# A change to a kernel

A Trainium2 kernel in raw Bass. Each change is traced through the code before it is run; then its result is given, and at the end why.

## The inputs

From the reference program:

~~~python
D_MODEL = 1024
BATCH = 1
SEQ = 256
DEPTH = 2
N_MEM = 256
RMS_EPS = 1e-6
N_SUBNORMS = 6
ML_HEADS = 4
ML_QK_DIM = D_MODEL // 2 // ML_HEADS
ML_V_DIM = D_MODEL // ML_HEADS
ML_CHUNK = 64
ML_GATE_CAP = 15.0
ML_IN_WIDTH = 2 * ML_HEADS * ML_QK_DIM + 2 * D_MODEL + 2 * ML_HEADS
SB_HEADS = 16
SB_HEAD_DIM = D_MODEL // SB_HEADS
SB_BLOCK = 128
XA_HEADS = 4
XA_HEAD_DIM = D_MODEL // XA_HEADS
D_FF = -(-8 * D_MODEL // (3 * 256)) * 256
N_ML_LAYERS = (DEPTH + 1) // 2
N_SB_LAYERS = DEPTH // 2
DEPTH_2 = 1
CHUNK = 64
Q_BLOCK = 128
EPS = 1e-6
HG_HEADS = 4
HG_DK = 128
HG_DV = 128
HG_WIDTH = HG_HEADS * HG_DK
FOX_HEADS = 8
FOX_DH = 64
FOX_WIDTH = FOX_HEADS * FOX_DH
MEM_HEADS = 4
MEM_DH = 128
MEM_WIDTH = MEM_HEADS * MEM_DH
N_BRANCH = 3
D_FF_2 = 2816
CONV_W = 3
IN_SPLITS = (HG_WIDTH, HG_WIDTH, HG_WIDTH, HG_WIDTH,
             FOX_WIDTH, FOX_WIDTH, FOX_WIDTH, FOX_HEADS,
             MEM_WIDTH, N_BRANCH * D_MODEL)
_drawn_inputs = setup_inputs
def setup_inputs(seed=0):
    out = dict(first_inputs(seed))
    for name, value in second_inputs(seed + 1).items():
        if name != "x":
            out[name + "_2"] = value
    return out
def setup_inputs(seed=0):
    import zlib
    import numpy as np
    out = dict(_drawn_inputs(seed))
    spreads = {}
    factors = {'ml_head_gain': 2.983,
     'mem_2': 2.677,
     'norm_mix_g_2': 8.0,
     'norm_mem_g_2': 8.0,
     'hgrn_lb_logits_2': 8.0,
     'hgrn_norm_g_2': 8.0,
     'fox_f_bias_2': 8.0,
     'fox_q_norm_g_2': 8.0,
     'fox_k_norm_g_2': 8.0,
     'mem_q_norm_g_2': 8.0,
     'mem_k_norm_g_2': 8.0,
     'norm_ffn_g_2': 8.0,
     'ffn_conv_b_2': 27.442}
    for name, (base, spread) in spreads.items():
        noise = np.random.default_rng([zlib.crc32(name.encode()), seed]).standard_normal(out[name].shape)
        drawn = base * np.exp(spread * noise) if base else spread * noise
        out[name] = __import__('jax').numpy.asarray(drawn.astype(out[name].dtype))
    for name, factor in factors.items():
        out[name] = (out[name] * factor).astype(out[name].dtype)
    return out
~~~

## The kernel

This version passes the check below. Parts that the changes do not touch are left out, as marked.

~~~python
from contextlib import ExitStack
import concourse.bass as bass
from concourse import mybir
ALU = mybir.AluOpType
ACT = mybir.ActivationFunctionType
AX = mybir.AxisListType
F32 = mybir.dt.float32
BF16 = mybir.dt.bfloat16
F32R = mybir.dt.float32r
U8 = mybir.dt.uint8
EPS = 1e-6
BIG = -1.0e30
D = 1024
NT = 2
FF = 2816
FT = FF // 128
NJ = FT // 2
NRAW = 3
NSP = 4
NAMES = """
K_act K_dve V_act V_dve act_step constants dve_step f_act f_cols f_conv f_first f_gate f_hi f_lo f_prod
f_tap2 f_up fb_in fx_e fx_m fx_p fx_pa fx_pd fx_s fx_t fx_v g1_in g2_in g3_in gains gains_T gate gb_in h_A
h_A01m h_cp h_d h_e h_f h_m1 h_m2 h_n h_o h_q h_r h_sq h_z half_sq heads_T heads_a heads_d heads_n hg_act
hn_r hn_sq hn_ss ho_r ho_sq ho_ss m2_act m2_dve mT_T mT_hi mT_lo m_T m_hi m_lo m_r m_sq m_x mem0_in0 mem0_in1
mem1_in0 mem1_in1 mg mg0 ml_act ml_cols ml_dec ml_dve ml_hs ml_log ml_num ml_og ml_p ml_qk ml_z mlv_act
mlv_dve mo_add mt n_T n_hi n_lo n_r n_sq n_x out pa_m pa_r pa_sq pool_step resid row_in0 row_in1 row_in2
row_in3 row_in4 row_in5 sb_a sb_hi sb_k sb_ln sb_lo sb_q sb_sp sb_v sb_w sb_z sbv_act sbv_dve tm_first w_hi
w_lo w_raw0 w_raw1 w_raw2 w_used x_in0 x_in1 xe xm xo xo_hi xp xq xs xt xv xw ya_hi ya_lo yb_hi yb_lo z_T
# ... lines 29 to 35 stand in the diff
        ("lb_e", 1)),
        "m2_act": (("mk_act", 1), ("mv_act", 1), ("h_ln", 1), ("hi_act", 1), ("fq_act", 1), ("fk_act", 1), ("f_ln",
        1), ("h_A01", 1), ("fv_act", 1), ("mq_act", 1)),
        "m2_dve": (("mk_dve", 1), ("mv_dve", 1), ("h_k", 1), ("h_G", 1), ("hi_dve", 1), ("fq_dve", 1), ("fk_dve", 1),
        ("f_u", 1), ("f_min", 1), ("f_c", 1), ("f_ng", 1), ("fv_dve", 1), ("f_gq", 1), ("f_cc", 1), ("mq_dve", 1)),
        "heads_T": (("ya_T", 4), ("fqT_T", 4), ("fkT_T", 4), ("mkT_T", 4), ("mqT_T", 4)),
        "heads_a": (("fqT_a", 2), ("fkT_a", 2), ("mkT_a", 2), ("mqT_a", 2)),
        "heads_d": (("fqT_d", 2), ("fkT_d", 2), ("mkT_d", 2), ("mqT_d", 2)),
        "heads_n": (("fq_n", 2), ("fk_n", 2), ("mq_n", 2), ("mk_n", 2)),
}
class Piece:
    def __init__(self, n, of, raw, hi, lo):
        self.n, self.of, self.raw, self.hi, self.lo = n, of, raw, hi, lo
class Chunk:
    def __init__(self, n, src, view, pieces, tm_no, cut):
        self.n, self.src, self.view, self.pieces, self.tm_no, self.cut = n, src, view, pieces, tm_no, cut
        self.end = pieces[-1].n + 1
class Rows:
    def __init__(self, h, l, sem, need):
        self.h, self.l, self.sem, self.need, self.met = h, l, sem, need, 0
class Tiles:
    def __init__(self, tiles):
        self.tiles = tiles
    def __getitem__(self, i):
        return self.tiles[i[1]][:, i[2]]
def build_program(nc, I, out):
    ctx = ExitStack()
    with ctx:
        def sb(name, shape, dt=F32):
            return ctx.enter_context(nc.sbuf_tensor(name, shape, dt))
        ps = ctx.enter_context(nc.psum_tensor("ps", [128, 8, 512], F32))
        raw = sb("raw", [128, NRAW, 2048])
        whi = sb("whi", [128, NSP, 1024], F32R)
        wlo = sb("wlo", [128, NSP, 1024], F32R)
        xr = sb("xr", [128, NT, D])
        xn = sb("xn", [128, NT, D])
        RR = sb("RR", [128, 11264], F32R)
        Kx = sb("Kx", [128, 8, 256])
        Vx = sb("Vx", [128, NT, D])
        grow = sb("grow", [128, 4, D])
        ident = sb("ident", [128, 128])
        identb = sb("identb", [128, 128], BF16)
        mInc = sb("mInc", [128, 128], BF16)
        mStr = sb("mStr", [128, 128], BF16)
# ... lines 80 to 90 stand in the diff
        def reg(off, n):
            return ar[:, off:off + n]
        def rr(off, k):
            return RR[:, off:off + 256 * k].rearrange("p (k t) -> p k t", t=256)
        taken = [0]
        def stat(n):
            o = taken[0]
            taken[0] += n
            return st[:, o:o + n]
        def stats(n):
            return [(stat(n), stat(n), stat(n)) for _ in range(NT)]
# ... lines 102 to 107 stand in the diff
        def heads(x, n):
            return x.rearrange("p (h d) -> p h d", h=n)
        def two(x):
            return x.rearrange("p (a c) -> p a c", a=2)
        x2 = I["x"].rearrange("o (t p) d -> p (o t) d", p=128)
        m1 = I["mem"].rearrange("o (t p) d -> p (o t) d", p=128)
        m2 = I["mem_2"].rearrange("o (t p) d -> p (o t) d", p=128)
        o2 = out.rearrange("o (t p) d -> p (o t) d", p=128)
        def gain1(l, i):
            return gcol[:, l * 48 + i * 8:l * 48 + i * 8 + 8]
        def gain2(r, n=8):
            return gcol[:, 96 + r:96 + r + n]
        def taps(j, k):
            return gcol[:, 149 + 22 * j + k:150 + 22 * j + k]
        C = {}
        order = []
        pieces = []
        def chunk(name, src, cut):
            n = len(order)
            cols, kt = src.shape[1], src.shape[0] // 128
            view = raw[:, n % NRAW, 0:kt * cols].rearrange("p (k c) -> p k c", c=cols)
# ... lines 129 to 220 left out
        S = {}
        for name in NAMES.split():
            S[name] = ctx.enter_context(nc.semaphore(name))
        before = {}
        for name, steps in SHARED.items():
            n = 0
            for what, times in steps:
                S[what], before[what] = S[name], n
                n += times
        def at(name, n):
            return S[name], before.get(name, 0) + n
        n_st = [stats(1) for _ in range(8)]
        half_sq = [(stat(1), stat(1)) for _ in range(NT)]
        m_st = [stats(1) for _ in range(2)]
        pa_st = [stats(1) for _ in range(6)]
        h_st, ho_st = stats(4), stats(4)
        hn_st = [stats(n) for n in (8, 8, 4, 4)]
        xa_st = [[(stat(2), stat(2), stat(2), stat(2)) for _ in range(4)] for _ in range(3)]
        fx_st = [(stat(8), stat(8), stat(8)) for _ in range(2)]
        junk, b15, acol, emc, fcc, gq8 = stat(8), stat(2), stat(16), stat(16), stat(16), stat(1)
        den_st = [(stat(4), stat(4), stat(4)) for _ in range(NT)]
        lb_mx, lb_e, lb_sum, lb, oml = stat(4), stat(8), stat(4), stat(4), stat(4)
        q3 = reg(0, 1024).rearrange("p (h t) -> p h t", h=4)
        k3 = reg(1024, 1024).rearrange("p (h t) -> p h t", h=4)
        V4 = reg(2048, 2064).rearrange("p (t h d) -> p t h d", t=2, h=4)
        DP = reg(4112, 1536).rearrange("p (h c) -> p h c", h=4)
# ... lines 247 to 253 stand in the diff
        f_tmp = [reg(512 * i, 512) for i in range(2)]
        f_prod = [reg(1024 + 512 * i, 512) for i in range(2)]
        f_sum = [reg(2048 + 512 * i, 512) for i in range(2)]
        qT = reg(0, 2048).rearrange("p (k t) -> p k t", k=8)
        kT = reg(2048, 2048).rearrange("p (k t) -> p k t", k=8)
        Vs = reg(4096, 2048).rearrange("p (t d) -> p t d", t=2)
        Sp = [reg(6144 + 768 * i, 768).rearrange("p (h c) -> p h c", h=2) for i in range(3)]
        Aw = [reg(8448 + 768 * i, 768).rearrange("p (h c) -> p h c", h=2) for i in range(2)]
        Oh2 = [r[:, 0:2, :] for r in Hr] + [XTh[:, 6:8, :]]
        Ol2 = [r[:, 2:4, :] for r in Hr] + [XTl[:, 6:8, :]]
        mk = Vx[:, 0, :].rearrange("p (t d) -> p t d", t=2)
        mv = Vx[:, 1, :].rearrange("p (t d) -> p t d", t=2)
        hq, hf, hk, hG = (reg(1024 * i, 1024).rearrange("p (h t) -> p h t", h=4) for i in range(4))
        KQ = [reg(4096, 1024), reg(1024, 1024)]
        Am = reg(5120, 1024).rearrange("p (g t) -> p g t", g=8)
        A01 = reg(6144, 512).rearrange("p (h t) -> p h t", h=4)
        hi = reg(6656, 1024).rearrange("p (t d) -> p t d", t=2)
        hg = reg(7680, 1024).rearrange("p (t d) -> p t d", t=2)
        fq, fk, fv, mq = (reg(8704 + 1024 * i, 1024).rearrange("p (t d) -> p t d", t=2) for i in range(4))
        fl, fc = reg(12800, 256)[0:8, :], fcr[:, :]
# ... lines 274 to 294 left out
        def tensor_program(pe):
# ... lines 296 to 352 left out
            def turn(src, nk, sem, need, banks, done, own=False):
                for t in range(NT):
                    pe.wait_ge(*at(sem, need[t]))
                    for k in range(nk):
                        b, half = (banks[k], 0) if own else half_bank(k, banks)
                        m = pe.transpose(ps[:, b, 256 * half + 128 * t:256 * half + 128 * t + 128],
                                         src[:, t, 128 * k:128 * k + 128], ident[:, :])
# ... lines 360 to 379 left out
            def weights(l, h):
# ... lines 381 to 383 left out
                for m in range(2):
                    for t in range(NT):
                        o = 256 * m + 128 * t
                        s = pe.transpose(ps[:, 6, o:o + 128], P_of[l][h % 3][:, t, 128 * m:128 * m + 128], ident[:, :])
# ... lines 388 to 467 left out
                down(NJ - 2)
                down(NJ - 1)
            pe.wait_ge(S["g1_in"], 16)
            pe.wait_ge(*at("ident", 1))
            pe.transpose(ps[:, 6, 0:96], grows[0:96, 0, :], ident[0:96, 0:96]).then_inc(S["gains_T"], 1)
            X = norm_rows(0)
            pe.wait_ge(S["n_lo"], 3)
            fm("mlq0", X, 0)
            fm("mlq1", X, 1)
            gate_rows("mlg", X, 2, 4, 2)
            fm("mlk0", X, 3)
            pe.wait_ge(*at("mlq0", 1))
            fm("mlk1", X, 0)
            pe.wait_ge(*at("mlq1", 1))
            tm("mlv0a", X, 0, 8, (1, 2), ("ml_fg", 1))
            tm("mlv0b", X, 4, 8, (1, 2))
            pe.wait_ge(*at("ml_a", 1))
            pe.wait_ge(*at("ml_d", 1))
            for t in range(NT):
                pe.transpose(ps[:, 4, 8 * t:8 * t + 4], av[:, 128 * t:128 * t + 128], ident[0:4, 0:4])
# ... lines 488 to 493 stand in the diff
                b = 4 + h
                if h == 0:
                    pe.wait_ge(*at("mlk0", 1))
                    tm_tile("mlv1a", X, 0, 8, 3, 0)
# ... lines 498 to 506 stand in the diff
            pe.wait_ge(S["ml_dec"], 4)
            pe.wait_ge(S["g2_in"], 13 * 16)
            pe.transpose(ps[:, 6, 0:53], grows[0:53, 1, :], ident[0:53, 0:53]).then_inc(S["gains_T"], 1)
            tm_tile("mlv1b", X, 4, 8, 3, 0)
            pe.wait_ge(S["gains"], 2)
            mem_rows(0, 0)
            tm_tile("mlv1b", X, 4, 8, 0, 1)
            pe.wait_ge(S["m_lo"], 4)
            for h in range(4):
                b = 4 + h
                pe.matmul(ps[:, b, 0:256], k3[:, h, 0:128], q3[:, h, :], start=True, stop=True)
                pe.matmul(ps[:, b, 256:384], k3[:, h, 128:256], q3[:, h, 128:256], start=True, stop=True).then_inc(S["ml_qk"], 1)
            pe.wait_ge(S["mlv_act"], 1)
            tm("mlo0a", X, 0, 8, (1, 2), ("mlv_dve", 1))
            pe.wait_ge(S["ml_p"], 4)
            mem_rows(0, 1)
            tm("mlo0b", X, 4, 8, (1, 2))
            pe.wait_ge(S["mlv_act"], 2)
            tm("mlo1a", X, 0, 8, (3, 0), ("mlv_dve", 2))
            tm("mlo1b", X, 4, 8, (3, 0))
            M = Rows(memTh, memTl, S["m_lo"], [k + 1 for k in range(8)])
            pe.wait_ge(S["m_lo"], 8)
            pe.wait_ge(*at("v_ones", 1))
# ... lines 530 to 574 left out
            def sb_scores(p):
                for h in range(2):
                    o = ps[:, 4 + 2 * (p % 2) + h, :]
                    r = slice(64 * h, 64 * h + 64)
                    pe.matmul(o[:, 0:128], identb[:, :], mStr[:, :], start=True, stop=False, skip_group_check=True)
                    pe.matmul(o[:, 256:384], identb[:, :], mStr[:, :], start=False, stop=False, skip_group_check=True)
                    pe.matmul(o[:, 0:256], kT[r, p, 0:128], qT[r, p, :], start=False, stop=False, skip_group_check=True)
                    m = pe.matmul(o[:, 256:384], kT[r, p, 128:256], qT[r, p, 128:256], start=False, stop=False,
                                  skip_group_check=True)
                m.then_inc(S["sb_z"], 1)
            def sb_weights(p):
                pe.wait_ge(S["sb_sp"], p + 1)
                for h in range(2):
                    o = ps[:, 4 + 2 * (p % 2) + h, :]
                    s = Sp[p % 3][:, h, :]
                    pe.matmul(o[:, 0:256], triN[:, :], s[:, 0:256], start=False, stop=False, skip_group_check=True)
                    pe.matmul(o[:, 128:256], onesN[:, :], s[:, 256:384], start=False, stop=False, skip_group_check=True)
                    m = pe.matmul(o[:, 256:384], triN[:, :], s[:, 256:384], start=False, stop=True, skip_group_check=True)
                m.then_inc(S["sb_w"], 1)
            def sb_values(p):
                c = 256 * (p % 2)
                pe.wait_ge(S["sb_a"], p + 1)
                for h in range(2):
                    o = ps[64 * h:64 * h + 64, 3, :]
                    d = 128 * p + 64 * h
                    pe.matmul(o[:, c:c + 256], Vs[:, 0, d:d + 64], Aw[p % 2][:, h, 0:256], start=True, stop=False,
                              skip_group_check=True)
                    m = pe.matmul(o[:, c + 128:c + 256], Vs[:, 1, d:d + 64], Aw[p % 2][:, h, 256:384], start=False,
                                  stop=True, skip_group_check=True)
                m.then_inc(S["sb_v"], 1)
            for i in range(10):
                if i == 0:
# ... lines 607 to 612 left out
                    pe.wait_ge(*at("ones", 3))
# ... lines 614 to 663 left out
            pe.transpose(ps[:, 4, 0:88], grows[0:88, 2, :], ident[0:88, 0:88]).then_inc(S["gains_T"], 1)
# ... lines 665 to 749 left out
                    if t == 0:
                        m = pe.matmul(o, Am[:, 2 * h, :], hi[:, 0, 128 * h:128 * h + 128], start=True, stop=True)
                    else:
                        if h == 0:
                            pe.wait_ge(*at("h_A01", 1))
                        pe.matmul(o, A01[:, h, :], hi[:, 0, 128 * h:128 * h + 128], start=True, stop=False)
                        m = pe.matmul(o, Am[:, 2 * h + 1, :], hi[:, 1, 128 * h:128 * h + 128], start=False, stop=True)
                m.then_inc(S["h_o"], 1)
            tm("fvb", X, 4, 8, (1, 2))
            turn(hg, 4, "h_z", (1, 2), (4, 5), "ya_T")
            pe.wait_ge(S["h_n"], 2)
            turn(fq, 4, "fq_n", (1, 2), (6, 7), "fqT_T")
            pe.wait_ge(*at("f_c", 1))
            pe.wait_ge(*at("fk_act", 1))
            for t in range(NT):
                m = pe.transpose(ps[:, 3, 8 * t:8 * t + 8], fc[:, 128 * t:128 * t + 128], ident[0:8, 0:8])
            m.then_inc(S["f_cols"], 1)
            pe.wait_ge(*at("f_u", 1))
            tm("mqa", X, 0, 8, (0, 1), ("fv_dve", 1))
            pe.wait_ge(S["ya_lo"], 4)
            turn(fk, 4, "fk_n", (1, 2), (4, 5), "fkT_T")
# ... lines 771 to 781 stand in the diff
                              skip_group_check=True)
                if h4 == 3:
                    m.then_inc(S["fx_s"], 1)
            def fox_weights(g):
                pe.wait_ge(S["fx_p"], 2 * g + 2)
                for h4 in range(4):
                    for i in range(3):
                        m = pe.transpose(ps[:, 4 + h4, 128 * i:128 * i + 128], Pf[:, h4, 128 * i:128 * i + 128], ident[:, :])
                    m.then_inc(S["fx_t"], 1)
            def fox_values(g):
                pe.wait_ge(S["fx_pa"], 2 * g + 2)
                pe.wait_ge(S["fx_pd"], 2 * g + 2)
                for h4 in range(4):
                    h, c = 4 * g + h4, 256 * (h4 // 2)
                    o = ps[64 * (h % 2):64 * (h % 2) + 64, 4, :]
                    pe.matmul(o[:, c:c + 256], fv[:, 0, 64 * h:64 * h + 64], PTf[:, h4, 0:256], start=True, stop=False,
                              skip_group_check=True)
                    m = pe.matmul(o[:, c + 128:c + 256], fv[:, 1, 64 * h:64 * h + 64], PTf[:, h4, 256:384], start=False,
                                  stop=True, skip_group_check=True)
                m.then_inc(S["fx_v"], 1)
            tm_tile("mqb", X, 4, 8, 0, 0)
            pe.wait_ge(*at("f_ng", 1))
# ... lines 804 to 893 left out
        def scalar_program(act):
# ... lines 895 to 907 left out
            def step(i):
                own[0] += 1
                i.then_inc(S["act_step"], 1)
                return own[0]
# ... lines 912 to 1010 left out
            act.wait_ge(*at("mhalf", 1))
            step(act.activation(junk, mhalf[:, :], ACT.Square))
# ... lines 1013 to 1024 left out
            act.activation(ig, ps[0:4, 2, 0:256], ACT.Tanh, bias=b15[0:4, 0:1], scale=1.0 / 15.0).then_inc(S["ml_ig"], 1)
            act.activation(fg, ps[0:4, 2, 256:512], ACT.Tanh, bias=b15[0:4, 1:2], scale=1.0 / 15.0).then_inc(S["ml_fg"], 1)
            act.wait_ge(*at("ml_fg", 1))
            act.wait_ge(S["act_step"], step(act.activation(fg, fg, ACT.Exp, scale=-15.0)))
            act.activation(fg, fg, ACT.Ln, bias=1.0).then_inc(S["ml_lf"], 1)
# ... lines 1030 to 1116 left out
            for i in range(10):
# ... lines 1118 to 1141 left out
                if i < 8:
                    b, s = 4 + 2 * (i % 2), Sp[i % 3]
                    act.wait_ge(S["sb_z"], i + 1)
                    act.wait_ge(S["act_step"], step(act.activation(s, ps[:, b:b + 2, 0:384], ACT.Abs)))
                    act.wait_ge(S["act_step"], step(act.activation(s, s, ACT.Exp, scale=-1.0)))
# ... lines 1147 to 1229 left out
            act.wait_ge(S["act_step"], step(act.activation(fc, fc, ACT.Exp)))
            act.activation(fc, fc, ACT.Ln, bias=1.0).then_inc(S["f_ln"], 1)
# ... lines 1232 to 1334 left out
        def vector_program(dve):
            made = [0]
            own = [0]
            def lo_to(n):
                while made[0] < min(n, len(pieces)):
                    p = pieces[made[0]]
                    dve.wait_ge(S["w_hi"], p.n + 1)
                    dve.tensor_tensor(p.lo, p.raw, p.hi.bitcast(F32), ALU.subtract).then_inc(S["w_lo"], 1)
# ... lines 1343 to 1345 left out
            def step(i):
                own[0] += 1
                i.then_inc(S["dve_step"], 1)
                return own[0]
# ... lines 1350 to 1353 left out
            def normed(no):
                for t in range(NT):
                    dve.wait_ge(S["n_r"], 2 * no + t + 1)
                    dve.tensor_scalar(xn[:, t, :], xr[:, t, :], n_st[no][t][2], None, ALU.mult).then_inc(S["n_x"], 1)
            def mem_normed(i):
                for t in range(NT):
                    dve.wait_ge(S["m_r"], 2 * i + t + 1)
                    dve.tensor_scalar(mem_n[i][:, t, :], mem_tm[:, t, :], m_st[i][t][2], None, ALU.mult).then_inc(S["m_x"], 1)
            def rest(h, l, bank, half, g, sem, need, done):
                dve.wait_ge(*at(sem, need))
                dve.scalar_tensor_tensor(l, ps[:, bank, 256 * half:256 * half + 256], g, h.bitcast(F32), ALU.mult,
                                         ALU.subtract).then_inc(S[done], 1)
# ... lines 1366 to 1374 left out
            def post_add(i):
                for t in range(NT):
                    dve.wait_ge(S["pa_sq"], 2 * i + t + 1)
                    dve.wait_ge(S[f"row_in{i}"], 16)
                    dve.tensor_tensor(heads(xn[:, t, :], 2), ps[:, 2 * t:2 * t + 2, :], heads(grow[:, i % 4, :], 2),
                                      ALU.mult).then_inc(S["pa_m"], 1)
                    dve.wait_ge(S["pa_m"], 2 * i + t + 1)
                    dve.wait_ge(S["pa_r"], 2 * i + t + 1)
                    dve.scalar_tensor_tensor(xr[:, t, :], xn[:, t, :], pa_st[i][t][2], xr[:, t, :], ALU.mult,
                                             ALU.add).then_inc(S["resid"], 1)
            def plain_add(first, second):
                for t in range(NT):
                    dve.wait_ge(S[(first, second)[t][0]], (first, second)[t][1])
                    dve.tensor_tensor(heads(xr[:, t, :], 2), heads(xr[:, t, :], 2), ps[:, 2 * t:2 * t + 2, :],
                                      ALU.add).then_inc(S["resid"], 1)
# ... lines 1390 to 1395 left out
            def soft(l, h, scale):
# ... lines 1397 to 1399 left out
                dve.wait_ge(S["dve_step"], step(dve.tensor_reduce(nm, two(ps[:, 4 + h % 2, :]), AX.X, ALU.max, negate=True)))
                dve.tensor_scalar(ns, nm, scale, None, ALU.mult).then_inc(S["xm"], 1)
                dve.wait_ge(S["xe"], 4 * l + h + 1)
                dve.wait_ge(S["dve_step"], step(dve.reciprocal(ri, sm)))
                dve.tensor_tensor(P, P, ri.unsqueeze(2).to_broadcast([128, 2, 256]), ALU.mult).then_inc(S["xp"], 1)
            def outputs(l, h, nk, dh, dl):
                dve.wait_ge(S["xo_hi"], 4 * l + h + 1)
                dve.tensor_tensor(dl[:, h * nk:h * nk + nk, :].rearrange("p a t -> p (a t)"), ps[:, 7, 0:256 * nk],
                                  dh[:, h * nk:h * nk + nk, :].rearrange("p a t -> p (a t)").bitcast(F32),
                                  ALU.subtract).then_inc(S["xo"], 1)
# ... lines 1410 to 1423 left out
            def feed_forward(f):
                for j in range(NJ):
# ... lines 1426 to 1428 left out
                    dve.tensor_reduce(two(f_sum[j % 2]), ps[:, 4:6, :].rearrange("p b (a t) -> p b t a", a=2), AX.X, ALU.add).then_inc(S["f_gate"], 1)
                    if f == 2:
                        a4, tmp = two(f_sum[j % 2]), two(f_tmp[j % 2])
                        dve.wait_ge(S["f_tap2"], j + 1)
                        for i in range(2):
                            k = 2 * j + i
                            dve.wait_ge(S["dve_step"], step(dve.scalar_tensor_tensor(
                                tmp[:, i, 1:256], a4[:, i, 0:255], taps(1, k), tmp[:, i, 1:256], ALU.mult, ALU.add)))
                            c = dve.scalar_tensor_tensor(tmp[:, i, 2:256], a4[:, i, 0:254], taps(0, k), tmp[:, i, 2:256],
                                                         ALU.mult, ALU.add)
# ... lines 1439 to 1441 left out
                    dve.tensor_reduce(two(f_prod[j % 2]), ps[:, 6:8, :].rearrange("p b (a t) -> p b t a", a=2), AX.X, ALU.add).then_inc(S["f_up"], 1)
                    dve.wait_ge(S["f_act"], e)
                    dve.wait_ge(S["f_up"], e)
                    dve.tensor_tensor(f_prod[j % 2], f_prod[j % 2], f_tmp[j % 2], ALU.mult).then_inc(S["f_prod"], 1)
                    dve.wait_ge(S["f_hi"], e)
                    dve.tensor_tensor(Hr[j % 3][:, 2:4, :].rearrange("p a t -> p (a t)"), f_prod[j % 2],
                                      Hr[j % 3][:, 0:2, :].rearrange("p a t -> p (a t)").bitcast(F32),
                                      ALU.subtract).then_inc(S["f_lo"], 1)
                    if j >= 2:
                        past(f"d{f}_{j - 2}")
                past(f"d{f}_{NJ - 2}")
            gain_columns(0)
            normed(0)
            lo_to(2)
            norm_lo(0, gain1(0, 0))
            lo_to(4)
            past("mlq0")
            pair(q3[:, 0:2, :], "mlq0", 0, "mlq0")
            past("mlq1")
            past("mlg")
            dve.wait_ge(S["gb_in"], 32)
            dve.tensor_scalar(b15[0:4, :], gb[0:4, 0:2], 1.0 / 15.0, None, ALU.mult).then_inc(S["ml_b15"], 1)
            dve.wait_ge(*at("ones", 1))
            dve.wait_ge(*at("ml_lf", 1))
            dve.wait_ge(S["dve_step"], step(dve.tensor_tensor_scan(spc, onesf[0:4, :], fg, 0.0, ALU.mult, ALU.add)))
            dve.scalar_tensor_tensor(av, ig, 15.0, spc, ALU.mult, ALU.add).then_inc(S["ml_a"], 1)
# ... lines 1468 to 1474 stand in the diff
            mem_normed(0)
            past("mlv0a")
            past("mlv0b")
            dve.wait_ge(S["ml_cols"], 1)
            dve.tensor_copy(acol, ps[:, 4, 0:16]).then_inc(S["ml_acol"], 1)
            dve.wait_ge(S["w_used"], end("mlv0b"))
            dve.tensor_copy(V4[:, 1, 0:2, 0:256], two(ps[:, 2, :])).then_inc(S["mlv_dve"], 1)
            past("mlv1a")
            gain_columns(1)
            mem_lo(0, 0, gain2(0))
            past("mlv1b")
            for h in range(4):
                dve.wait_ge(S["ml_qk"], h + 1)
                dve.wait_ge(S["ml_dec"], 4)
                dve.scalar_tensor_tensor(DP[:, h, :], ps[:, 4 + h, 0:384], 128.0 ** -0.5, DP[:, h, :], ALU.mult,
                                         ALU.mult).then_inc(S["ml_p"], 1)
            dve.wait_ge(S["w_used"], end("mlv1b"))
            dve.tensor_copy(V4[:, 1, 2:4, 0:256], two(ps[:, 0, :])).then_inc(S["mlv_dve"], 1)
            past("mlo0a")
            mem_lo(0, 1, gain2(0))
            l0, l1 = gcol[:, 136:140], gcol[:, 140:144]
            dve.wait_ge(S["gains"], 2)
            dve.wait_ge(S["dve_step"], step(dve.tensor_tensor(lb_mx, l0, l1, ALU.max)))
            dve.tensor_tensor(lb_e[:, 0:4], l0, lb_mx, ALU.subtract)
            dve.tensor_tensor(lb_e[:, 4:8], l1, lb_mx, ALU.subtract).then_inc(S["lb_e"], 1)
            dve.wait_ge(*at("lb_exp", 1))
            dve.wait_ge(S["dve_step"], step(dve.tensor_tensor(lb_sum, lb_e[:, 0:4], lb_e[:, 4:8], ALU.add)))
            dve.wait_ge(S["dve_step"], step(dve.reciprocal(lb_sum, lb_sum)))
            dve.wait_ge(S["dve_step"], step(dve.tensor_tensor(lb, lb_e[:, 0:4], lb_sum, ALU.mult)))
            bounds = step(dve.tensor_scalar(oml, lb, -1.0, 1.0, ALU.mult, ALU.add))
            past("mlo0b")
            past("mlo1b")
            for t in range(NT):
# ... lines 1508 to 1510 left out
                dve.wait_ge(S["dve_step"], step(dve.tensor_copy(dn, ps[:, 4:8, 256:257].rearrange("p h o -> p (h o)"))))
                dve.wait_ge(*at("ml_em", 1))
                dve.wait_ge(S["dve_step"], step(dve.scalar_tensor_tensor(dm, dn, -1.0, emc[:, 8 * t + 4:8 * t + 8],
                                                                         ALU.mult, ALU.max)))
                dve.wait_ge(S["dve_step"], step(dve.tensor_tensor(dn, dn, dm, ALU.max)))
                dve.wait_ge(S["dve_step"], step(dve.reciprocal(rd, dn)))
                dve.tensor_tensor(hs, ps[:, 4:8, 0:256], rd.unsqueeze(2).to_broadcast([128, 4, 256]),
                                  ALU.mult).then_inc(S["ml_hs"], 1)
                dve.wait_ge(S["h_r"], t + 1)
                dve.wait_ge(S["ml_og"], 4)
                for h in range(4):
                    z = dve.scalar_tensor_tensor(hs[:, h, :], hs[:, h, :], h_st[t][2][:, h:h + 1],
                                                 og[:, t, 256 * h:256 * h + 256], ALU.mult, ALU.mult)
                z.then_inc(S["ml_z"], 1)
                if not t:
                    past("K0_0")
                    dve.wait_ge(*at("levels", 1))
# ... lines 1528 to 1567 left out
            for i in range(10):
# ... lines 1569 to 1590 left out
                if i < 8:
                    b, s = 4 + 2 * (i % 2), Sp[i % 3]
                    dve.wait_ge(S["sb_ln"], i + 1)
                    dve.scalar_tensor_tensor(s, ps[:, b:b + 2, 0:384], 0.0, s, ALU.max, ALU.add).then_inc(S["sb_sp"], 1)
                if i >= 2 and i % 2:
                    p = (i - 2) // 2
                    dve.wait_ge(S["sb_hi"], p + 1)
                    dve.tensor_tensor(Ol2[p], two(ps[:, 3, :]), Oh2[p].bitcast(F32), ALU.subtract).then_inc(S["sb_lo"], 1)
# ... lines 1599 to 1625 left out
            dve.wait_ge(S["dve_step"], bounds)
            for h in range(4):
                dve.wait_ge(S["h_f"], h // 2 + 1)
                f = dve.tensor_scalar(hf[:, h, :], hf[:, h, :], oml[:, h:h + 1], lb[:, h:h + 1], ALU.mult, ALU.add)
            dve.wait_ge(S["dve_step"], step(f))
            dve.tensor_scalar(hk, hf, -1.0, 1.0, ALU.mult, ALU.add).then_inc(S["h_k"], 1)
            dve.wait_ge(*at("h_ln", 1))
            for h in range(4):
                for t in range(NT):
                    G = dve.tensor_tensor_scan(hG[:, h, 128 * t:128 * t + 128], onesf[:, 0:128],
                                               hf[:, h, 128 * t:128 * t + 128], 0.0, ALU.mult, ALU.add)
            G.then_inc(S["h_G"], 1)
            kflat, gflat = reg(2048, 1024), reg(3072, 1024)
            def decayed(i):
# ... lines 1640 to 1644 left out
                dve.tensor_tensor(kq.rearrange("p (b c) -> p b c", c=2 * L), gr,
                                  gr[:, :, L - 1:L].to_broadcast([128, 512 // L, 2 * L]), ALU.subtract).then_inc(S["h_d"], 1)
                dve.wait_ge(S["h_e"], 2 * i + 1)
                dve.tensor_tensor(early(kq, L), early(kq, L), early(kflat, L), ALU.mult).then_inc(S["h_m1"], 1)
            def kept(j, i):
                b = 4 + 2 * (j % 2)
                dve.wait_ge(S["h_A"], j + 1)
                if j == 0:
                    dve.wait_ge(*at("am0", 1))
                    dve.wait_ge(*at("levels", 1))
                    dve.copy_predicated(Am, lvl[:, 7, :].unsqueeze(1).to_broadcast([128, 8, 128]),
# ... lines 1656 to 1659 left out
                dve.copy_predicated(Am.rearrange("p g (b h l) -> p g b h l", h=2, l=1 << i)[:, :, :, 1, :],
                                    mask.unsqueeze(1).to_broadcast([128, 8, 64 >> i, 1 << i]),
                                    ps[:, b, :].rearrange("p (g b l) -> p g b l", g=8, l=1 << i)).then_inc(S["h_cp"], 1)
            def head_sums(n):
                src, nh = hn_src[n]
                for t in range(NT):
                    dve.wait_ge(S["hn_sq"], 2 * n + t + 1)
                    dve.tensor_reduce(hn_st[n][t][0], heads(sqa[n][:, 512 * t:512 * t + 512], nh), AX.X,
                                      ALU.add).then_inc(S["hn_ss"], 1)
            def head_scaled(n, done):
                src, nh = hn_src[n]
                for t in range(NT):
                    dve.wait_ge(S["hn_r"], 2 * n + t + 1)
                    x = heads(src[:, t, :], nh)
                    dve.tensor_tensor(x, x, hn_st[n][t][2].unsqueeze(2).to_broadcast([128, nh, 512 // nh]),
                                      ALU.mult).then_inc(S[done], 1)
            def turned(dst, bank, g, sem, done):
                for k in (0, 2):
                    dve.wait_ge(*at(sem, 3))
                    dve.tensor_scalar(dst[:, k, :], ps[:, bank, 128 * k:128 * k + 256], g, None, ALU.mult).then_inc(S[done], 1)
# ... lines 1680 to 1697 left out
            first_tile(fq[:, 0, :], "fqb", 0, "fq_dve")
            kept(5, 4)
            decayed(6)
            past("fka")
            kept(6, 5)
            head_sums(0)
            dve.wait_ge(S["h_A"], 7)
            dve.tensor_tensor(kq7[:, :, 0, :], G4[:, :, 0, :], G4[:, :, 0, 127:128].to_broadcast([128, 4, 128]),
                              ALU.subtract).then_inc(S["h_d"], 1)
            dve.wait_ge(S["h_e"], 15)
            dve.tensor_tensor(kq7[:, :, 0, :], kq7[:, :, 0, :], k4[:, :, 0, :], ALU.mult).then_inc(S["h_m1"], 1)
            past("fkb")
            first_tile(fk[:, 0, :], "fkb", 2, "fk_dve")
            kept(7, 6)
            past("ff")
            dve.wait_ge(S["w_used"], end("ff"))
            dve.wait_ge(S["fb_in"], 16)
            dve.tensor_scalar(fl, ps[0:8, 0, 0:256], gb[0:8, 2:3], None, ALU.add).then_inc(S["f_u"], 1)
            dve.wait_ge(*at("f_u", 1))
            dve.scalar_tensor_tensor(fc, fl, -1.0, fl, ALU.mult, ALU.min).then_inc(S["f_min"], 1)
            dve.wait_ge(*at("f_ln", 1))
# ... lines 1719 to 1725 stand in the diff
                dve.wait_ge(S["ho_sq"], t + 1)
                dve.tensor_reduce(ho_st[t][0], heads(KQ[0][:, 512 * t:512 * t + 512], 4), AX.X, ALU.add).then_inc(S["ho_ss"], 1)
            head_sums(1)
            for t in range(NT):
                o = KQ[0][:, 512 * t:512 * t + 512]
                dve.wait_ge(S["ho_r"], t + 1)
                dve.tensor_tensor(heads(o, 4), heads(ps[:, 6 + t, :], 4), ho_st[t][2].unsqueeze(2).to_broadcast([128, 4, 128]),
                                  ALU.mult).then_inc(S["h_n"], 1)
                dve.wait_ge(S["h_n"], t + 1)
                dve.wait_ge(S["hg_act"], t + 1)
                dve.tensor_tensor(hg[:, t, :], hg[:, t, :], o, ALU.mult).then_inc(S["h_z"], 1)
            past("fvb")
            first_tile(fv[:, 0, :], "fvb", 1, "fv_dve")
            for k in range(4):
                b, half = half_bank(k, (4, 5))
                rest(yah[:, k, :], yal[:, k, :], b, half, gain2(48, 1), "ya_hi", k + 1, "ya_lo")
            head_scaled(1, "fk_n")
            dve.tensor_scalar(gq8, gcol[:, 147:148], 0.125, None, ALU.mult).then_inc(S["f_gq"], 1)
            dve.wait_ge(*at("f_gq", 1))
            turned(fqT, 6, gq8, "fqT_T", "fqT_d")
# ... lines 1746 to 1755 left out
            def fox_max(g):
# ... lines 1757 to 1759 left out
                for t in range(NT):
                    m, fcol = mx[:, 4 * t:4 * t + 4], fcc[:, 8 * t + 4 * g:8 * t + 4 * g + 4]
                    dve.wait_ge(S["dve_step"], step(dve.tensor_reduce(m, ps[:, 4:8, cols[t]], AX.X, ALU.max)))
                    dve.wait_ge(S["dve_step"], step(dve.tensor_tensor(m, m, fcol, ALU.add)))
                    dve.tensor_tensor(m, fcol, m, ALU.subtract).then_inc(S["fx_m"], 1)
            def fox_scaled(g):
                mx, sm, ri = fx_st[g]
                dve.wait_ge(S["fx_e"], g + 1)
                dve.wait_ge(S["dve_step"], step(dve.reciprocal(ri, sm)))
                for t in range(NT):
                    dve.tensor_tensor(Pf[:, :, cols[t]], Pf[:, :, cols[t]],
                                      ri[:, 4 * t:4 * t + 4].unsqueeze(2).to_broadcast([128, 4, 128 * (t + 1)]),
                                      ALU.mult).then_inc(S["fx_p"], 1)
# ... lines 1773 to 1776 left out
            def fox_outputs(g):
                dve.wait_ge(S["yb_hi"], g + 1)
                dve.tensor_tensor(ybl[:, 2 * g:2 * g + 2, :], two(ps[:, 4, :]), ybh[:, 2 * g:2 * g + 2, :].bitcast(F32),
                                  ALU.subtract).then_inc(S["yb_lo"], 1)
# ... lines 1781 to 1797 left out
            def branch(name, i, banks, dst, sem):
                for t in range(NT):
                    dve.wait_ge(*((S["w_used"], end(name)) if t else (S["tm_first"], C[name].tm_no)))
                    dve.wait_ge(S["gate"], 2 * i + t + 1)
                    dve.tensor_tensor(dst(t), ps[:, banks[t], :], sig(i, t), ALU.mult).then_inc(S[sem], 1)
            def first_branch(half, banks):
                branch(f"br0{half}a", half, banks, lambda t: mg[:, t, 512 * half:512 * half + 512], "mg0")
            def next_branch(name, i, banks, n):
                for t in range(NT):
# ... lines 1807 to 1810 left out
                    dve.tensor_tensor(bt[:, 512 * t:512 * t + 512], ps[:, banks[t], :], sig(i, t), ALU.mult).then_inc(S["mt"], 1)
# ... lines 1812 to 1836 left out
            for half, name in enumerate(("mo2", "mo3")):
                c = slice(512 * half, 512 * half + 512)
                for t in range(NT):
                    dve.wait_ge(*((S["w_used"], end(name)) if t else (S["tm_first"], C[name].tm_no)))
                    dve.tensor_tensor(xr[:, t, c], xr[:, t, c], ps[:, 2 * t + half, :], ALU.add).then_inc(S["mo_add"], 1)
# ... lines 1842 to 1846 left out
        def gpsimd_program(pool):
            own = [0]
            def step(i):
                own[0] += 1
                i.then_inc(S["pool_step"], 1)
                return own[0]
            def rstd(stat3, n, cnt, sem, need, done):
                ss, m, r = stat3
                pool.wait_ge(*at(sem, need))
                pool.wait_ge(S["pool_step"], step(pool.tensor_scalar(m, ss, 1.0 / cnt, EPS, ALU.mult, ALU.add)))
                pool.tensor_tensor(r, m, mhalf[:, 0:n], ALU.pow).then_inc(S[done], 1)
            def norm(no):
                for t in range(NT):
                    rstd(n_st[no][t], 1, D, "n_sq", 2 * no + t + 1, "n_r")
            def mem_norm(i):
                for t in range(NT):
                    rstd(m_st[i][t], 1, D, "m_sq", 2 * i + t + 1, "m_r")
            def post_norm(i):
                for t in range(NT):
                    rstd(pa_st[i][t], 1, D, "pa_sq", 2 * i + t + 1, "pa_r")
            def load_row(i):
                pool.dma_start(grow[:, i % 4, :],
                               I["norm_gains"][i // 3, 2 * (i % 3) + 1, :].partition_broadcast(128)).then_inc(S[f"row_in{i}"], 16)
            def head_norm(n):
                nh = hn_src[n][1]
                for t in range(NT):
                    rstd(hn_st[n][t], nh, 512 // nh, "hn_ss", 2 * n + t + 1, "hn_r")
            pool.memset(ident[:, :], 0.0)
            z = step(pool.memset(identb[:, :], 0.0))
            pool.memset(mhalf[:, :], -0.5).then_inc(S["mhalf"], 1)
            pool.wait_ge(S["pool_step"], z)
            pool.affine_select(ident[:, :], ident[:, :], [[-1, 128]], ALU.not_equal, 1.0, base=0,
                               channel_multiplier=1).then_inc(S["ident"], 1)
            pool.wait_ge(*at("mhalf", 1))
# ... lines 1881 to 1886 stand in the diff
                                   channel_multiplier=cm).then_inc(S["masks"], 1)
            z = step(pool.memset(triN[:, :], -1.0))
            pool.memset(onesf[:, :], 1.0).then_inc(S["ones"], 1)
            pool.memset(onesN[:, :], -1.0).then_inc(S["ones"], 1)
            pool.wait_ge(S["pool_step"], z)
            pool.affine_select(triN[:, :], triN[:, :], [[-1, 128]], ALU.is_ge, 0.0, base=0,
                               channel_multiplier=1).then_inc(S["ones"], 1)
            lf = Kx[:, 0:4, :].rearrange("p a (i t) -> p (a i) t", t=128)
            z = step(pool.memset(lf, 0.0))
            pool.wait_ge(S["pool_step"], z)
            for i in range(7):
                L = 1 << i
                v = late(lf[:, i, :], L)
                pool.wait_ge(S["pool_step"], step(pool.memset(v, 1.0)))
                pool.wait_ge(S["pool_step"], step(pool.affine_select(
                    v, v, [[-2 * L, 64 // L], [0, L]], ALU.is_ge, 0.0, base=0, channel_multiplier=1)))
                step(pool.affine_select(v, v, [[2 * L, 64 // L], [0, L]], ALU.is_ge, 0.0, base=L - 1, channel_multiplier=-1))
            z = step(pool.affine_select(lf[:, 7, :], lf[:, 7, :], [[-1, 128]], ALU.not_equal, 1.0, base=0, channel_multiplier=1))
            pool.wait_ge(S["pool_step"], z)
            pool.tensor_copy(lvl[:, :, :], lf).then_inc(S["levels"], 1)
            row = 0
# ... lines 1908 to 1924 left out
            pool.memset(V4[:, :, :, 256:257], 1.0).then_inc(S["v_ones"], 1)
# ... lines 1926 to 1951 left out
            for i in range(7):
                kq = late(KQ[i % 2], 1 << i)
                pool.wait_ge(S["h_e"], 2 * i + 2)
                pool.tensor_tensor(kq, kq, late(qflat, 1 << i), ALU.mult).then_inc(S["h_m2"], 1)
            head_norm(0)
            pool.wait_ge(S["h_e"], 16)
            pool.tensor_tensor(kq7[:, :, 1, :], kq7[:, :, 1, :], q4[:, :, 1, :], ALU.mult).then_inc(S["h_m2"], 1)
# ... lines 1959 to 1963 left out
            for n, half in enumerate((0, 0, 1, 1)):
                for t in range(NT):
# ... lines 1966 to 1970 left out
                    pool.tensor_tensor(dst, dst, bt[:, 512 * t:512 * t + 512], ALU.add).then_inc(S["mg"], 1)
            for t in range(NT):
                ss, m, r = n_st[7][t]
                pool.wait_ge(S["half_sq"], 3 + t)
                pool.wait_ge(S["pool_step"], step(pool.tensor_scalar(m, half_sq[t][0], half_sq[t][1], EPS, ALU.add, ALU.add)))
                pool.tensor_tensor(r, m, mhalf[:, 0:1], ALU.pow).then_inc(S["n_r"], 1)
# ... lines 1977 to 2025 left out
~~~

## The check

Each version is built for the chip and then run in the instruction-level simulator with its race detector on. The run must end, and the outputs must be finite and agree with the reference within bounds. A version can fail by a data race, a semaphore race, a deadlock, NaN or inf, wrong values, a read of memory that it has not written, or a refusal by the build. The simulator fills memory that was never written with NaN and refuses most reads of bytes that still belong to an earlier tile. The race detector takes semaphore waits and drains, with what follows from them, as order. Queue order serves between TensorE's matmuls and transposes, except in the row-tile case below; on another engine it does not order a compute instruction's write after an earlier compute instruction's read, whatever the distance. It also counts as data races, when nothing orders them, two engines on one PSUM bank and 32-partition quadrant, reads included; two matmuls from different row tiles of one tiling mode into one bank and quadrant; and two Pool instructions in which different Q7 cores both read or both write the same 16 partitions, the cores being counted from each operand's start partition. A wait on an engine's compute instruction covers its earlier compute instructions. Most reads of SBUF or PSUM bytes last written under another tensor's name are refused, padding included.

## Change 1, to the kernel above

~~~diff
--- before.py
+++ after.py
@@ -29,7 +29,7 @@
 z_hi z_lo
 """
 SHARED = {
-        "constants": (("mhalf", 1), ("ident", 1), ("identb", 1), ("masks", 3), ("ones", 3), ("levels", 1), ("v_ones",
+        "constants": (("mhalf", 1), ("ident", 1), ("identb", 1), ("sel", 2), ("masks", 3), ("ones", 3), ("levels", 1), ("v_ones",
         1), ("am0", 1)),
         "ml_act": (("mlq1", 1), ("ml_ig", 1), ("ml_fg", 1), ("ml_lf", 1), ("mlk1", 1), ("ml_em", 1), ("lb_exp", 1)),
         "ml_dve": (("mlq0", 1), ("ml_b15", 1), ("ml_a", 1), ("ml_d", 1), ("ml_ng", 1), ("mlk0", 1), ("ml_acol", 1),
@@ -80,11 +80,12 @@
         mRow = sb("mRow", [128, 128], BF16)
         triN = sb("triN", [128, 128])
         onesN = sb("onesN", [128, 128])
+        selr = sb("selr", [128, 8], F32R)
         lvl = sb("lvl", [128, 8, 128], U8)
         onesf = sb("onesf", [128, 256])
         gcol = sb("gcol", [128, 240])
         mhalf = sb("mhalf", [128, 8])
-        st = sb("st", [128, 600])
+        st = sb("st", [128, 592])
         gb = sb("gb", [128, 4])
         fcr = sb("fcr", [8, 256])
         ar = sb("ar", [128, 13056])
@@ -102,6 +103,7 @@
         XTh, XTl, memTh, memTl = rr(0, 8), rr(2048, 8), rr(4096, 8), rr(6144, 8)
         XT2 = RR[:, 0:4096].rearrange("p (a k t) -> p k a t", a=2, t=256)
         Hr = [rr(8192 + 1024 * i, 4) for i in range(3)]
+        lg = RR[:, 10240:10496]
         grows = reg(12288, 384).rearrange("p (n c) -> p n c", n=3)
         mem_tm = reg(10240, 2048).rearrange("p (t d) -> p t d", t=2)
         mem_n = [reg(5648, 2048).rearrange("p (t d) -> p t d", t=2), reg(6144, 2048).rearrange("p (t d) -> p t d", t=2)]
@@ -247,7 +249,7 @@
         og = reg(5648, 2048).rearrange("p (t d) -> p t d", t=2)
         sq = reg(9488, 512)
         rows = reg(7696, 1792).rearrange("p (n t) -> p n t", t=256)
-        ig, fg, spc, av, mv_, dv, ng = (rows[0:4, i, :] for i in range(7))
+        ig, fg, spc, av, mv_, dv = (rows[0:4, i, :] for i in range(6))
         xq = [reg(512 * i, 512).rearrange("p (k t) -> p k t", k=2) for i in range(3)]
         P_of = [[reg(b + 512 * i, 512).rearrange("p (t m) -> p t m", t=2) for i in range(3)] for b in (1536, 1536, 5120)]
         PT_of = [[reg(b + 1536 + 512 * i, 512).rearrange("p (m t) -> p m t", m=2) for i in range(2)] for b in (1536, 1536, 5120)]
@@ -488,6 +490,7 @@
                 m = pe.transpose(ps[:, 4, 8 * t + 4:8 * t + 8], dv[:, 128 * t:128 * t + 128], ident[0:4, 0:4])
             m.then_inc(S["ml_cols"], 1)
             pe.wait_ge(*at("identb", 1))
+            pe.wait_ge(*at("sel", 2))
             pe.wait_ge(*at("masks", 3))
             pe.wait_ge(*at("ml_ng", 1))
             for h in (1, 2, 3, 0):
@@ -498,9 +501,9 @@
                     pe.wait_ge(*at("ml_acol", 1))
                 pe.matmul(ps[:, b, 0:128], identb[:, :], mInc[:, :], start=True, stop=False, skip_group_check=True)
                 pe.matmul(ps[:, b, 256:384], identb[:, :], mInc[:, :], start=False, stop=False, skip_group_check=True)
-                sel = ident[0:4, h:h + 1].to_broadcast([4, 128])
-                pe.matmul(ps[:, b, 0:256], sel, ng, start=False, stop=False, skip_group_check=True)
-                pe.matmul(ps[:, b, 256:384], sel, ng[:, 128:256], start=False, stop=True,
+                sel = selr[:, h:h + 1].to_broadcast([128, 128])
+                pe.matmul(ps[:, b, 0:256], sel, lg, start=False, stop=False, skip_group_check=True)
+                pe.matmul(ps[:, b, 256:384], sel, lg[:, 128:256], start=False, stop=True,
                           skip_group_check=True).then_inc(S["ml_log"], 1)
             pe.wait_ge(*at("mlk1", 1))
             tm_tile("mlv1a", X, 0, 8, 0, 1)
@@ -771,11 +774,11 @@
             def fox_head(g, h4):
                 h, b = 4 * g + h4, 4 + h4
                 r = slice(64 * (h % 2), 64 * (h % 2) + 64)
-                sel = ident[0:8, h:h + 1].to_broadcast([8, 128])
+                sel = selr[:, h:h + 1].to_broadcast([128, 128])
                 pe.matmul(ps[:, b, 0:128], identb[:, :], mRow[:, :], start=True, stop=False, skip_group_check=True)
                 pe.matmul(ps[:, b, 256:384], identb[:, :], mRow[:, :], start=False, stop=False, skip_group_check=True)
-                pe.matmul(ps[:, b, 0:128], sel, fl[:, 0:128], start=False, stop=False, skip_group_check=True)
-                pe.matmul(ps[:, b, 128:384], sel, fl, start=False, stop=False, skip_group_check=True)
+                pe.matmul(ps[:, b, 0:128], sel, lg[:, 0:128], start=False, stop=False, skip_group_check=True)
+                pe.matmul(ps[:, b, 128:384], sel, lg, start=False, stop=False, skip_group_check=True)
                 pe.matmul(ps[:, b, 0:128], fqT[r, h // 2, 0:128], fkT[r, h // 2, 0:128], start=False, stop=False,
                           skip_group_check=True)
                 m = pe.matmul(ps[:, b, 128:384], fqT[r, h // 2, 128:256], fkT[r, h // 2, :], start=False, stop=True,
@@ -1468,7 +1471,9 @@
             dve.wait_ge(*at("ml_a", 1))
             dve.wait_ge(S["dve_step"], step(dve.tensor_tensor_scan(mv_, av, av, 0.0, ALU.max, ALU.max)))
             dve.tensor_tensor(dv, spc, mv_, ALU.subtract).then_inc(S["ml_d"], 1)
-            dve.tensor_scalar(ng, mv_, -1.0, None, ALU.mult).then_inc(S["ml_ng"], 1)
+            dve.wait_ge(*at("sel", 2))
+            dve.wait_ge(S["dve_step"], step(dve.tensor_scalar(lg[0:4, :], mv_, -1.0, None, ALU.mult)))
+            dve.scalar_tensor_tensor(lg[32:36, :], mv_, -1.0, lg[0:4, :].bitcast(F32), ALU.mult, ALU.subtract).then_inc(S["ml_ng"], 1)
             past("mlk0")
             pair(k3[:, 0:2, :], "mlk0", 3, "mlk0")
             past("mlk1")
@@ -1719,7 +1724,8 @@
             dve.wait_ge(S["dve_step"], step(dve.scalar_tensor_tensor(fl, fl, 0.0, fc, ALU.min, ALU.subtract)))
             dve.tensor_tensor_scan(fc, onesf[0:8, :], fl, 0.0, ALU.mult, ALU.add).then_inc(S["f_c"], 1)
             dve.wait_ge(*at("f_c", 1))
-            dve.tensor_scalar(fl, fc, -1.0, None, ALU.mult).then_inc(S["f_ng"], 1)
+            dve.wait_ge(S["dve_step"], step(dve.tensor_scalar(lg[0:8, :], fc, -1.0, None, ALU.mult)))
+            dve.scalar_tensor_tensor(lg[32:40, :], fc, -1.0, lg[0:8, :].bitcast(F32), ALU.mult, ALU.subtract).then_inc(S["f_ng"], 1)
             head_scaled(0, "fq_n")
             past("fva")
             for t in range(NT):
@@ -1881,6 +1887,8 @@
             norm(0)
             pool.affine_select(identb[:, :], identb[:, :], [[-1, 128]], ALU.not_equal, 1.0, base=0,
                                channel_multiplier=1).then_inc(S["identb"], 1)
+            pool.memset(lg.bitcast(F32), 0.0).then_inc(S["sel"], 1)
+            pool.tensor_tensor(selr[:, :], ident[:, 0:8], ident[:, 32:40], ALU.add).then_inc(S["sel"], 1)
             for m, cm, st_, base in ((mInc, -1, 1, 0), (mStr, -1, 1, -1), (mRow, 1, -1, 0)):
                 pool.wait_ge(S["pool_step"], step(pool.memset(m[:, :], 0.0)))
                 pool.affine_select(m[:, :], m[:, :], [[st_, 128]], ALU.is_ge, BIG, base=base,
~~~

### Trace

1. The diff, hunk by hunk.
- SHARED: "constants" gains ("sel", 2) between identb and masks.
- Allocation: selr [128, 8] F32R is new, and `st` goes from 600 to 592 columns.
- `lg = RR[:, 10240:10496]` is a new view.
- Row `ng` is dropped from `rows`.
- TensorE, first mixer: a wait on sel is added, and `sel`/`ng` (4 rows, F32) become `selr`/`lg` (128 rows, F32R) into banks 4+h.
- TensorE, fox_head: the same swap replaces `ident`/`fl`.
- VectorE, first mixer: a wait on sel, a step-counted write of lg[0:4], and a residual write to lg[32:36] that carries ml_ng.
- VectorE, fox: lg[0:8], then lg[32:40], which carries f_ng.
- Pool: a memset of lg and an add into selr, each incrementing sel.

2. Space. selr takes 8 × 4 = 32 bytes per partition, and `st` gives back 8 × 4 = 32 bytes. Both sizes of `st` (2400 and 2368 bytes) are multiples of 32, so the net is zero. Do the statistics still fit? The printed calls give:
- n_st 8·6 = 48, half_sq 4, m_st 12, pa_st 36, which is 100;
- h_st and ho_st 48, which is 148;
- hn_st 6·24 = 144, which is 292;
- xa_st 96, which is 388; fx_st 48, which is 436;
- junk through gq8 59, which is 495;
- den_st 24, which is 519; the lb group 24, which is 543.
543 is below 592. Any further stat call among left-out lines has 49 columns.

3. Semaphore counts. Shared order: mhalf 1, ident 2, identb 3, sel 5, masks 8, ones 11, levels 12. Pool issues `identb` then memset, then the add, then the three masks, which is the list order. at("sel", 2) is a wait for 5, and masks becomes 8. All these increments come from one engine. Could the wait for 5 pass with the add unfinished? The fifth increment is the add's own, and nothing on another engine touches this semaphore, so no.

4. Pool's read of ident. `pool.tensor_tensor(selr[:, :], ident[:, 0:8], ident[:, 32:40], ALU.add)` reads what affine_select wrote on the same engine. The Trainium skill warns, on its GPSIMD page, that consecutive Pool instructions are no barrier between cores. Between them stands norm(0), whose rstd does `pool.wait_ge(S["pool_step"], step(pool.tensor_scalar(...)))`; that tensor_scalar is issued after the ident select, and a wait on it covers earlier ones. The read is ordered. All operands start at partition 0, so cores match. The memset of lg shares no bytes with the add.

5. Contents of selr. Column h is ident[:, h] + ident[:, 32+h]: 1 at rows h and 32+h, 0 elsewhere. Broadcast over 128 columns, the product is lg[h] + lg[32+h] on every output partition. For h = 0, 3 and 7 the rows are 0/32, 3/35 and 7/39, all inside what VectorE writes (4 rows for the first mixer, where h ≤ 3, and 8 for fox).

6. First-mixer writes. `dve.wait_ge(*at("sel", 2))` orders the Pool memset before lg[0:4]. mv_ was already waited through dve_step. hi = round(-mv) is waited before `scalar_tensor_tensor(lg[32:36, :], mv_, -1.0, lg[0:4, :].bitcast(F32), ALU.mult, ALU.subtract)`, giving -mv - hi. Both inputs start in quadrant 0, so the two-input hang the Trainium skill describes on its VectorE page does not arise; the output starts at 32, a quadrant boundary. ml_ng is on the last write, and TensorE waits on it before the loop. Rows 4..31 and 36..127 hold the memset's zeros, not NaN. The sign matches the old ng.

7. Does the new wait form a cycle? Pool reaches sel after norm(0), which needs n_sq; VectorE waits sel only after normed(0) and the scan. Masks, further along Pool's queue, were already awaited by TensorE at this point. No cycle.

8. Aliasing. Hr[2] = rr(8192 + 2048, 4) spans 10240..11263, so lg is its k = 0 slice. Early writers of RR use XT (0..4095) and memT (4096..8191), which miss it. The printed uses of Hr[2] are feed_forward and `Oh2[2]`. They come after the decay work gated by ml_log. The exact ScalarE lines are left out.

9. Fox phase. Rows 8..31 and 40..127 now hold residue from the feed-forward. Is 0 × residue harmful? The residue is finite and under the RR name, so it contributes zero. Rows 0..7 and 32..39 are fresh: hi is waited by dve_step, and lo carries f_ng. TensorE waits f_ng before the heads. Earlier TensorE reads of Hr[2]: with NJ = 11, j = 8 is the last with j % 3 = 2, and `past(f"d{f}_{NJ - 2}")` awaits d9, later than d8. VectorE's write is ordered. Does yah, ybh or another left-out view lie in 10240..10495 while fox_head still reads lg? Those definitions are left out, so nothing printed shows a clash.

10. Matmul legality. Stationary and moving are both F32R, 128 partitions, moving widths 128 and 256, output 384 columns of one bank at most. start=True remains on the identb matmul at 0:128; later matmuls overwrite where bits are clear, unchanged columns as before. A zero-step stationary was used with `ident` in F32. Row tiles: the new operands fill all 128 rows, like identb, so no smaller row tile is added. The Trainium skill does not say whether an F32R operand region may be cleared by an F32-typed memset; VectorE and Pool write the selected data as F32R.

11. Precision. hi + lo is the same split the weights use (`p.raw`, `p.hi`, ALU.subtract), so -mv and -fc reach PSUM with nearly full fp32 precision. selr's ones and zeros are exact. `fl` is no longer overwritten after f_c, and its earlier value has no later printed reader.

12. Weighing. No printed line gives a certain fault. The riskiest access is lg inside Hr[2] at the fox phase, closed by the d{f}_9 wait before it and f_ng after it; the remaining doubts are a left-out alias and the builder's view of the F32-typed clear. The forecast is that the version passes.

Verdict before the run: it passes the check (chance of passing: 73 in 100).

### Result

The version passed the check.

## Why change 1 passed

A near version failed with a data race:

~~~text
PsumBankConflict: PSUM bank conflict (core 0): PE WRITE(ps) and the earlier PE WRITE(ps) both use PSUM bank 5, partitions 0-31, and nothing orders them: the earlier instruction is PE instruction #5351 and engine PE is only synchronized with PE instructions through #5317. PSUM collision: two Tensor Engine matmuls from different row tiles (stationary operands at SBUF partitions 0 and 64, tiling mode 64x128) write the same PSUM bank quadrant (partitions 0-127 and 0-127) without ordering. The PE array runs different row tiles of one tiling mode concurrently; on trn2 this is NRT error 1004 (PSUM_COLLISION) at 4 or more fp32 columns per matmul and silently wrong sums at 1-2 columns.
[cut]
~~~

From that version to this one (the hunks that bear on the fault; one other is left out):

~~~diff
--- before.py
+++ after.py
@@ -775,9 +775,9 @@
                 h, b = 4 * g + h4, 4 + h4
                 r = slice(64 * (h % 2), 64 * (h % 2) + 64)
-                sel = selr[0:40, h:h + 1].to_broadcast([40, 128])
+                sel = selr[:, h:h + 1].to_broadcast([128, 128])
                 pe.matmul(ps[:, b, 0:128], identb[:, :], mRow[:, :], start=True, stop=False, skip_group_check=True)
                 pe.matmul(ps[:, b, 256:384], identb[:, :], mRow[:, :], start=False, stop=False, skip_group_check=True)
-                pe.matmul(ps[:, b, 0:128], sel, lg[0:40, 0:128], start=False, stop=False, skip_group_check=True)
-                pe.matmul(ps[:, b, 128:384], sel, lg[0:40, :], start=False, stop=False, skip_group_check=True)
+                pe.matmul(ps[:, b, 0:128], sel, lg[:, 0:128], start=False, stop=False, skip_group_check=True)
+                pe.matmul(ps[:, b, 128:384], sel, lg, start=False, stop=False, skip_group_check=True)
                 pe.matmul(ps[:, b, 0:128], fqT[r, h // 2, 0:128], fkT[r, h // 2, 0:128], start=False, stop=False,
                           skip_group_check=True)
@@ -1888,6 +1888,6 @@
             pool.affine_select(identb[:, :], identb[:, :], [[-1, 128]], ALU.not_equal, 1.0, base=0,
                                channel_multiplier=1).then_inc(S["identb"], 1)
-            pool.memset(lg[0:40, :].bitcast(F32), 0.0).then_inc(S["sel"], 1)
-            pool.tensor_tensor(selr[0:40, :], ident[0:40, 0:8], ident[0:40, 32:40], ALU.add).then_inc(S["sel"], 1)
+            pool.memset(lg.bitcast(F32), 0.0).then_inc(S["sel"], 1)
+            pool.tensor_tensor(selr[:, :], ident[:, 0:8], ident[:, 32:40], ALU.add).then_inc(S["sel"], 1)
             for m, cm, st_, base in ((mInc, -1, 1, 0), (mStr, -1, 1, -1), (mRow, 1, -1, 0)):
                 pool.wait_ge(S["pool_step"], step(pool.memset(m[:, :], 0.0)))
~~~

The riskiest place is `fox_head`, in heads with odd `h`. There `r = slice(64 * (h % 2), 64 * (h % 2) + 64)` takes `fqT` and `fkT` from partitions 64 to 127, and these matmuls add into the bank that the `sel` matmuls have just written. The check's rule, restated by the message and by the Trainium skill's PSUM page, is that two matmuls from different row tiles of one tiling mode must not write one bank and quadrant unordered.

The near version used `selr[0:40, h:h + 1]` with `lg[0:40, ...]`. Forty rows evidently became a 64-row tile at partition 0. The next `fqT` matmul is a 64-row tile at partition 64: the message's "SBUF partitions 0 and 64, tiling mode 64x128". Bank 5 is `4 + h4` with `h4` 1, so `h` is 1 or 5, both odd. The message gives ids, not lines; but among the printed matmuls into bank 5 the repair changes only `sel`, and the matmul that follows it from partition 64 is `fqT`, so the pair is `sel` against `fqT`.

Here `selr[:, h:h + 1].to_broadcast([128, 128])` and `lg` fill all 128 rows, so `sel` is not a row tile of the 64-row mode. `pool.memset(lg.bitcast(F32), 0.0)` keeps the extra rows defined for the first mixer; in `fox_head` they hold the finite residue of step 9, and the full `selr` add has them multiplied by zero. The kernel before the change used 8 rows, likely a smaller tiling mode than 64x128, which protected the same banks.

The trace in hindsight. The forecast was right. Step 10 decided it: "the new operands fill all 128 rows, like identb, so no smaller row tile is added". It never set this against the 64-row `fqT` matmuls at partition 64, so the real rival stayed unnamed, and step 12 ranked the `lg` alias as riskiest instead.

Step 8 is false in "The printed uses of Hr[2] are feed_forward and `Oh2[2]`": `Ol2` also takes `r[:, 2:4, :]` of each `Hr`, which for `Hr[2]` is columns 10752 to 11263, outside `lg`.

The result settles, for the check, the F32-typed clear and the feared left-out alias in steps 8 and 9. Those steps, and step 9's order through `past`, rested on left-out lines. A chip run of either version: not run.

To carry over. When a change alters how many rows a matmul contracts over, compare its row tile and tiling mode with every other matmul into the same PSUM bank, above all those whose operands start at partition 64.
